# A change to a kernel

A Trainium2 kernel in raw Bass. Each change is traced through the code before it is run; then its result is given, and at the end why.

## The inputs

From the reference program:

~~~python
D_MODEL = 1024
BATCH = 1
SEQ = 1024
DEPTH = 1
DEC_BATCH = 8
DEC_SEQ = 16
PAST_LEN = 256
CHUNK = 64
HEAD_DIM = 64
D_MIX = D_MODEL
D_FOX = D_MIX // 4
H_FOX = D_FOX // HEAD_DIM
D_BAND = D_MIX // 4
H_BAND = D_BAND // HEAD_DIM
D_LRU = D_MIX // 2
LRU_BLOCKS = 8
LRU_BW = D_LRU // LRU_BLOCKS
LRU_CONV = 4
RGLRU_C = 8.0
BAND_PREV = 8
BAND_LEN = (BAND_PREV + 1) * CHUNK
BAND_KEEP = BAND_PREV * CHUNK
REL_CLIP = 128
N_REL = REL_CLIP + CHUNK
D_FF = 3 * D_MODEL
FFN_CONV = 3
FOX_QBLOCK = 128
RMS_EPS = 1e-6
NEG_INF = -1e30
ATTN_SCALE = HEAD_DIM ** -0.5
SPLIT_SIZES = (D_FOX, D_FOX, D_FOX, H_FOX, D_LRU, D_LRU, D_BAND, D_BAND, D_BAND)
N_IN = 3 * D_FOX + H_FOX + 2 * D_LRU + 3 * D_BAND
kernel_name = 'hybrid_streaming_encoder_step'
~~~

The reference program's inputs, by name, type and shape:

~~~text
x_prompt: float32 [1, 1024, 1024]
x_sample: float32 [8, 16, 1024]
cache_fox_k: float32 [1, 8, 256, 4, 64]
cache_fox_v: float32 [1, 8, 256, 4, 64]
cache_fox_logf: float32 [1, 8, 256, 4]
cache_band_k: float32 [1, 8, 256, 4, 64]
cache_band_v: float32 [1, 8, 256, 4, 64]
state_lru_h: float32 [1, 8, 512]
state_lru_conv: float32 [1, 8, 3, 512]
state_ffn_conv: float32 [1, 8, 2, 3072]
norm_g: float32 [1, 4, 1024]
w_in: float32 [1, 1024, 2564]
b_forget: float32 [1, 4]
lru_conv_w: float32 [1, 4, 512]
lru_conv_b: float32 [1, 512]
lru_wa: float32 [1, 8, 64, 64]
lru_ba: float32 [1, 512]
lru_wx: float32 [1, 8, 64, 64]
lru_bx: float32 [1, 512]
lru_lambda: float32 [1, 512]
rel_bias: float32 [1, 4, 192]
w_out: float32 [1, 1024, 1024]
w_up: float32 [1, 1024, 6144]
ffn_conv_w: float32 [1, 3, 3072]
ffn_conv_b: float32 [1, 3072]
w_down: float32 [1, 3072, 1024]
~~~

## The kernel

This version passes the check below. Parts that the changes do not touch are left out, as marked.

~~~python
import itertools
from contextlib import ExitStack
import concourse.bass as bass
from concourse import mybir
F32 = mybir.dt.float32
F32R = mybir.dt.float32r
BF16 = mybir.dt.bfloat16
ALU = mybir.AluOpType
ACT = mybir.ActivationFunctionType
AX = mybir.AxisListType
P = 128
D = 1024
KD = D // P
SEQ = 1024
NPT = SEQ // P
NS, TS = 8, 16
T = SEQ + NS * TS
NT = T // P
CW = T // 3
PAST = 256
CHUNK, HD = 64, 64
# ... lines 22 to 28 left out
PW = CW
HALF = SEQ // 2
HT = HALF // P
KH = KD // 2
# ... lines 33 to 36 left out
QS = -(HD ** -0.5)
# ... lines 38 to 40 left out
LH = LCONV - 1
LPAD = LH + SEQ + NS * (LH + TS)
LW = LPAD - LH
FH = FCONV - 1
# ... lines 45 to 57 left out
def unit_half(w, u, half):
    n = KD // 2 * (FVW if u == FV else DH)
    return w[:, 2048 * (u % 3) + half * n:2048 * (u % 3) + (half + 1) * n]
def unit_of(w, u):
    width = FVW if u == FV else DH
    return w[:, 2048 * (u % 3):2048 * (u % 3) + KD * width].rearrange("p (k c) -> p k c", k=KD)
MIX_OF_X = [0, 1, 6, 7]
def projection_outputs():
    outs = []
    for u, (kind, _) in enumerate(UNITS):
        first = {"x": 2 * (u - 1), "y": 2 * (u - 3)}.get(kind, 0)
        if kind != "bk":
            outs += [(kind, u, first + c) for c in range(3 if kind in KV else 2)]
    for j, after in enumerate(GATES_AFTER):
# ... lines 72 to 75 left out
OUTS = projection_outputs()
NO = len(OUTS)
# ... lines 78 to 80 left out
def attention_steps():
# ... lines 82 to 95 left out
    units = pairs_of("kf") + with_turns(among_fox, fox) + with_turns(among_band, band)
# ... lines 97 to 99 left out
STEPS = attention_steps()
NSTEP = len(STEPS)
NUNIT = NSTEP // 2
REAL = [n for n, st in enumerate(STEPS) if st[0][0] != "k"]
# ... lines 104 to 106 left out
KEY_TURNS = [n for n, st in enumerate(STEPS) if st[0] == "kt"]
FIRST = {kind: min(n for n in REAL if STEPS[n][0] == kind) for kind in ("pf", "sf", "pb", "sb")}
LAST = {kind: max(n for n in REAL if STEPS[n][0] == kind) for kind in ("pf", "sf", "pb", "sb")}
# ... lines 110 to 120 left out
def key_blocks(step):
    if step[0] == "pf":
        return 0, step[2] + 1
    first = max(0, step[2] - 4)
    return first, step[2] - first + 1
# ... lines 126 to 155 left out
B_CHAIN, B_P2, B_P3, B_S, B_P5, B_P4, B_ST = range(7)
FIRST_G1, FIRST_V1, FIRST_S, FIRST_G2, FIRST_V2 = 0, 1, 2, 3, 7
S1, S2, S4, GATE, S3, VAL, W11 = range(1, 8)
SUM1, SUM2, SUM4, SUM3 = range(1, 5)
def split_count(j, name):
    if isinstance(j, int) and j == 0:
# ... lines 162 to 167 stand in the diff
STATES_AT, STATE_ROWS_AT = range(4, 10), range(8, 14)
X1_BACK_AT = range(8, 8 + 2 * NT, 2)
LAST_STEPS = range(NSTEPS_D - 4, NSTEPS_D)
DOWN_STEPS = []
# ... lines 172 to 180 left out
        self.eng, self.sem, self.base, self.n = eng, sem, 0, 0
# ... lines 182 to 185 left out
def encoder_step(nc, i, o):
    with ExitStack() as ctx:
        def sb(name, shape, dt=F32, stack=ctx):
            return stack.enter_context(nc.sbuf_tensor(name, shape, dt))
        def sem(name):
            return ctx.enter_context(nc.semaphore(name))
# ... lines 192 to 199 left out
        with ExitStack() as s:
            act_hi = sb("act_hi", [P, KD, T], F32R, s)
            act_lo = sb("act_lo", [P, KD, T], F32R, s)
# ... lines 203 to 218 left out
        sb("region_a", [P, 2 * KD * T])
# ... lines 220 to 256 left out
        with ExitStack() as s:
            mix_r = sb("mix_r", [P, KD, T], F32R, s)
        mix = sb("mix", [P, KD, T])
# ... lines 260 to 274 left out
        with ExitStack() as s:
            sb("probs_gap", [P, 2 * 2048], F32, s)
            early_hi = sb("early_hi", [P, KD, P], F32R, s)
            early_lo = sb("early_lo", [P, KD, P], F32R, s)
# ... lines 279 to 301 left out
        PS = ctx.enter_context(nc.psum_tensor("PS", [P, 8, 512], F32))
# ... lines 303 to 305 left out
        rel_dram = nc.dram_tensor("rel_scratch", [P, H * 384], F32, kind="Internal")
        f_dram = nc.dram_tensor("f_scratch", [DFF, T], F32, kind="Internal").ap()
        kv_dram = {k + "_scr": nc.dram_tensor(k + "_scratch", [T, DH], F32, kind="Internal").ap() for k in ("bk", "bv")}
# ... lines 309 to 333 left out
        EPSC = 32
# ... lines 335 to 354 left out
        hi_ready = sem("hi_ready")
        lo_ready = sem("lo_ready")
        raw_loaded = [sem("raw_loaded0"), sem("raw_loaded1")]
        w_hi_ready = sem("w_hi_ready")
        w_lo_ready = sem("w_lo_ready")
# ... lines 360 to 365 stand in the diff
        decay_ready = sem("decay_ready")
        root_ready = sem("root_ready")
        lru_done = sem("lru_done")
        lam_exp = sem("lam_exp")
        lam_ready = sem("lam_ready")
# ... lines 371 to 400 left out
        scores_ready = sem("scores_ready")
        scores_used = [sem("scores_used0"), sem("scores_used1")]
# ... lines 403 to 481 left out
        def wait_fk_used(eng, t):
# ... lines 483 to 485 left out
            else:
                eng.wait_ge(out_used, j + 1)
# ... lines 488 to 491 left out
        def mix_parts(i):
            t = W_OUT_ORDER[i]
            cols = slice(t * P, (t + 1) * P)
            if i == 0:
                return mix[:, :, cols], early_hi[:, :, :], early_lo[:, :, :]
            return mix[:, :, cols], act_hi[:, :, cols], act_lo[:, :, cols]
        def ring(r, tiles, spare):
            assert COUNT[FIRST["pb"]] % 4 == 0 and NREAL % 4 == 0
            assert all(STEPS[n][0] == "pb" and STEPS[n][2] == 0 for n in REAL[NREAL - 4:])
# ... lines 501 to 515 left out
        def keys_of(n):
            st = STEPS[n]
            if st[0] == "kt":
                return kt_s[:, 2 * st[1]:2 * st[1] + 2, :, :].rearrange("p b t c -> p (b t c)"), 1024
            cols, w = (slice(0, SEQ), SEQ) if st[1] < 2 else (slice(SEQ, T), P)
            return (kt_f if st[0] == "kf" else kt_b)[:, st[1] % 2, cols], w
        def up_weight(name, part):
            if name == "s2":
                return mix_r[:, KH * part:KH * (part + 1), SEQ:T]
            if name[0] == "s":
                return s_split[:, ("s1", "s3", "s4").index(name), part, :, :]
# ... lines 527 to 545 left out
        def turned_y2(i):
            b0 = 6 if i == NT - 1 else 4
# ... lines 548 to 554 left out
        def first_keys(n):
            assert NO % 2 == 1 and STEPS[n] == ("kf", n)
            if n < 2:
                return PS[:, (6, 4)[n]:(8, 6)[n], :].rearrange("p b c -> p (b c)")
            return PS[:, 3, (n - 2) * P:(n - 1) * P]
        def turned_x(t):
            b0 = 6 - 2 * (t % 2)
# ... lines 562 to 564 left out
        def _(sp):
# ... lines 566 to 571 left out
            def load_half(r, dst, src):
                if r >= 2:
                    sp.wait_ge(w_lo_ready, r - 1)
                sp.dma_start(dst, src).then_inc(raw_loaded[r % 2], 16)
# ... lines 576 to 593 left out
            sp.wait_ge(out_done, NO)
# ... lines 595 to 632 left out
            def load_next_up(j):
                if isinstance(j, int) and j == 0:
                    sp.wait_ge(up_lo_ready, split_count(0, GATE))
# ... lines 636 to 638 left out
                sp.wait_ge(up_lo_ready, split_count(j, VAL))
# ... lines 640 to 648 left out
            def load_down(n):
                tiles, k = divmod(n, FT)
                if n == 0:
                    sp.wait_ge(up_lo_ready, split_count(FT - 1, GATE))
                    sp.wait_ge(sums_ready, sum_count(FT - 1, SUM3))
                elif n == 1:
                    sp.wait_ge(up_lo_ready, split_count(FT - 1, VAL))
# ... lines 656 to 685 left out
        def _(pool):
# ... lines 687 to 707 left out
            for slot, row, src in loads:
                pool.dma_start(chan_rows[row:row + src.shape[0], slot, :], src).then_inc(chan_loaded, 16)
            assert len(loads) == 12
            step(pool.memset(gate_w[:, :, :, :], 0.0))
            for k, name in enumerate(("lru_wa", "lru_wx")):
                src = i[name][0].rearrange("(j two) d e -> two d j e", two=2)
# ... lines 714 to 717 left out
            for s, lot in enumerate(STORES):
                pool.wait_ge(out_used, KV_OUTS[s] + 1)
                for name, t0, n, c in lot:
                    dst = kv_dram.get(name)
                    if dst is None:
                        dst = kv_out[name]
# ... lines 724 to 755 left out
            pool.wait_ge(out_done, last_output(NU - 2) + 1)
            pool.dma_start(cum_b[:, :, :], cum_dram.rearrange("(a h) c -> a h c", a=1).to_broadcast([P, H, SEQ]))\
                .then_inc(cum_loaded, 16)
            pool.wait_ge(out_done, NO)
# ... lines 760 to 766 left out
            pool.wait_ge(scores_ready, 4)
# ... lines 768 to 776 left out
            for b2 in range(2):
                for h in range(H):
                    src = bass.AP(rel_dram, 127 + h * 384, [[pitch - 1, TS], [1, P + TS]])
                    row = 64 * b2 + TS * h
                    pool.dma_start(band_bias_s[row:row + TS, P:SK], src).then_inc(rel_skewed, 16)
            def load_cache_k(name):
                src = i[name][0].rearrange("b (k p) h d -> p b k (h d)", p=P)
                for half, dst in enumerate((cache_k_low, cache_k_high)):
                    pool.dma_start(dst[:, :, :, :], src[:, 4 * half:4 * half + 4]).then_inc(cache_k_loaded, 16)
            def load_cache_v(name):
                src = i[name][0].rearrange("b (k p) h d -> p b k (h d)", p=P)
                for half in range(2):
                    pool.dma_start(cache_v[:, 4 * half:4 * half + 4, :, :], src[:, 4 * half:4 * half + 4])\
# ... lines 790 to 793 left out
            pool.wait_ge(scores_ready, KEY_TURNS[NS // 2 - 1] + 1)
# ... lines 795 to 797 left out
            def fourth_operand(i):
                t, n = W_OUT_ORDER[i] % HT, seconds_until(i + 1)
                pool.wait_ge(t_summed, n)
                left = mix[:, KH:KD, t * P:(t + 1) * P]
                pool.tensor_tensor(left, mix[:, KH:KD, HALF + t * P:HALF + (t + 1) * P], left, ALU.subtract)\
# ... lines 803 to 811 left out
            def first_sums(j):
                pool.wait_ge(up_gate_loaded, j * 16 + 16)
                pool.wait_ge(up_val_loaded, j * 16 + 16)
                if isinstance(j, int) and j == 1:
# ... lines 816 to 822 left out
            def last_sums(j):
                if isinstance(j, int) and j == 1:
# ... lines 825 to 829 left out
                if isinstance(j, int) and j == 1:
# ... lines 831 to 833 left out
                pool.wait_ge(up_lo_ready, split_count(j, GATE))
# ... lines 835 to 846 left out
        def _(act):
            step = Chain(act, act_step)
            def norm_hi(t):
                act.wait_ge(x_turned, t + 1)
                act.activation(act_hi[:, :, t * P:(t + 1) * P], turned_x(t), ACT.Copy).then_inc(hi_ready, 1)
            def split_hi(r, dst):
                act.wait_ge(raw_loaded[r % 2], 16 * (r // 2 + 1))
                act.activation(dst, raw_half(r), ACT.Copy).then_inc(w_hi_ready, 1)
            def split_unit_half(u, half):
                split_hi(2 * u + half, unit_half(w_hi_all, u, half))
            def take_fk(t):
# ... lines 858 to 862 left out
                else:
                    act.wait_ge(out_done, j + 1)
                act.activation(stage[:, j % 2, c, :], PS[:, t % 4, 0:DH], ACT.Copy)\
                   .then_inc(fk_used if c < 2 else out_used, 1)
            act.wait_ge(eps_ready, 1)
            act.activation(stat[:, TMP:TMP + 1], stat[:, EPSC:EPSC + 1], ACT.Sqrt)
            for t in range(NT):
# ... lines 870 to 875 left out
                act.activation(stat[:, RM0 + t:RM0 + t + 1], stat[:, SS0 + t:SS0 + t + 1], ACT.Sqrt,
                               scale=1.0 / D, bias=stat[:, EPSC:EPSC + 1]).then_inc(rms_ready, 1)
# ... lines 878 to 885 left out
            norm_hi(NT - 1)
            for t in range(NT - 3, NT):
                take_fk(t)
            def split_unit(u):
                if u >= 3:
# ... lines 891 to 896 stand in the diff
                banks = PS[:, 3 * (n % 2):3 * (n % 2) + 3, :]
                if n < NFK:
                    pass
                elif kind == "x":
                    act.wait_ge(out_done, n + 1)
                    act.activation(mix[:, MIX_OF_X[j], :].rearrange("p (b c) -> p b c", b=3), banks[:, :, 0:CW],
                                   ACT.Copy).then_inc(out_used, 1)
                    if j == 0:
                        act.wait_ge(chan_turned, 1)
                        act.activation(chan[:, 0:4, :].rearrange("p s c -> p (s c)"), PS[:, 6, :], ACT.Copy)\
                           .then_inc(chan_ready, 1)
                        act.activation(chan[:, 4:6, :].rearrange("p s c -> p (s c)"), PS[:, 7, 0:256], ACT.Copy)\
                           .then_inc(chan_ready, 1)
                        act.wait_ge(lam_exp, 1)
                        act.activation(stat[:, TMP + LT:TMP + 2 * LT], stat[:, TMP:TMP + LT], ACT.Exp, scale=-1.0)\
                           .then_inc(lam_exp_ready, 1)
                elif kind == "y":
                    act.wait_ge(out_done, n + 1)
                    act.activation(mix[:, 2 + j, :].rearrange("p (b c) -> p b c", b=3), banks[:, :, 0:CW],
                                   ACT.Gelu_apprx_tanh).then_inc(out_used, 1)
                elif kind in ("gate_r", "gate_i"):
# ... lines 918 to 921 left out
                    act.wait_ge(out_done, n + 1)
# ... lines 923 to 925 left out
                    act.activation((gate_r, gate_i)[g][:, :].rearrange("p (b c) -> p b c", b=3),
                                   banks[:, :, 0:LW // 3], ACT.Sigmoid, bias=lru_const(5 + g, j)).then_inc(out_used, 1)
                    if g:
                        act.wait_ge(out_used, n + 1)
                        if j == 0:
                            act.wait_ge(lam_ready, 2)
                        step(act.activation(xpad[:, 0:LW], gate_r[:, :], ACT.Tanh, scale=stat[:, SP4 + j:SP4 + j + 1]))
                        act.activation(gate_r[:, :], gate_r[:, :], ACT.Exp, scale=stat[:, SP8 + j:SP8 + j + 1])\
                           .then_inc(decay_ready, 1)
                        act.activation(xpad[:, 0:LW], xpad[:, 0:LW], ACT.Sqrt).then_inc(root_ready, 1)
                elif kind in KV:
                    act.wait_ge(out_done, n + 1)
                    for part in range(2 if kind == "bv" else 1):
                        if staged >= 2:
                            act.wait_ge(stage_stored[staged % 2], 16 * stores_until(staged % 2, staged - 2))
                        ins = act.activation(stage[:, staged % 2, :, :], banks[:, :, DH * part:DH * (part + 1)], ACT.Copy)
                        staged += 1
                    if kind == "fv":
                        ins = act.activation(logf[:, 3 * j:3 * j + 3, :], banks[:, :, DH:FVW], ACT.Copy)
# ... lines 945 to 950 stand in the diff
                    if kind == "fq" and j == 0:
                        act.wait_ge(state_turned, 1)
                        act.activation(state_rows[0:36, :], PS[0:36, 7, :], ACT.Copy).then_inc(rows_ready, 1)
                        act.wait_ge(fa_arg_ready, 1)
                        act.activation(stat[:, TMP + 72:TMP + 108], stat[:, TMP + 36:TMP + 72], ACT.Exp, scale=-1.0)\
# ... lines 956 to 959 left out
                if n + 1 == NO or OUTS[n + 1][0] not in ("gate_r", "gate_i"):
# ... lines 961 to 963 left out
            def widths(n):
                st = STEPS[n]
                return SK if st[0][0] == "s" else P * key_blocks(st)[1]
            def turned_back(r):
# ... lines 968 to 976 left out
                w = 3 * P if STEPS[n][0][0] == "s" else widths(n)
                act.activation(probs_t_of(r)[:, 0:w], PS[:, 4:6, :].rearrange("p b c -> p (b c)")[:, 0:w], ACT.Copy)\
                   .then_inc(probs_t_ready, 1)
            def exponent(n):
                r = COUNT[n]
                act.wait_ge(scores_used[n % 2], n // 2 + 1)
# ... lines 983 to 994 stand in the diff
            def out_split(q):
                if q == 0:
                    act.wait_ge(scores_ready, LAST["sb"] + 1)
                if q == 6:
# ... lines 999 to 1005 stand in the diff
                if is_real(m + 1):
                    exponent(2 * (m + 1) + 1)
                if is_real(m):
                    turned_back(COUNT[2 * m + 1])
                if is_real(m + 2):
                    exponent(2 * (m + 2))
                elif m + 2 < NUNIT:
                    take_keys(2 * (m + 2) + 1)
# ... lines 1014 to 1018 left out
            act.wait_ge(scores_ready, NSTEP)
# ... lines 1020 to 1024 left out
            def part_hi(source, dst):
                return act.activation(dst, source, ACT.Copy)
# ... lines 1027 to 1030 left out
            def gate_hi(j):
                act.wait_ge(up_gate_loaded, j * 16 + 16)
                part_hi(raw[:, 0, :], up_w[:, 0, :]).then_inc(up_hi_ready, 1)
# ... lines 1034 to 1041 left out
            def h2_half(i):
# ... lines 1043 to 1045 left out
                if t < NPT:
                    k0, k1 = (0, KD) if not is_second(i) else (KH, KD) if is_left(t) else (0, KH)
                    act.activation(mix[:, k0:k1, c0:c0 + P], turned[:, k0:k1, :], ACT.Copy).then_inc(h2_kept, 1)
                act.activation(act_hi[:, :, c0:c0 + P], turned, ACT.Copy).then_inc(h2_hi, 1)
            def down_hi(n):
                if n >= 4:
                    act.wait_ge(step_done, n - 3)
                elif n == 0:
                    act.wait_ge(p5_done, FT - 1)
                elif n == 2:
                    act.wait_ge(p7_done, FT - 1)
                elif n == 3:
                    act.wait_ge(s_done, FT)
                act.wait_ge(dw_loaded[n % 2], 16 * (n // 2 + 1))
                act.activation(down_weight(n, 0), raw[:, n % 2, :], ACT.Copy).then_inc(dw_hi_ready, 1)
                act.wait_ge(f_loaded[n % 2], 16 * (n // 2 + 1))
                act.activation(f_split[:, n % 4, 0, :], f_loaded_into(n), ACT.Copy).then_inc(f_hi_ready, 1)
            def take_bank(done, count, bank, out, copied):
                act.wait_ge(done, count)
                act.activation(out, PS[:, bank, :], ACT.Copy).then_inc(copied, 1)
            gate_left, gate_right = gate_pad[:, FH:FH + HALF], gate_pad[:, FH + HALF:FH + SEQ]
            val_left, val_right = val_sum[:, 0:HALF], val_sum[:, HALF:SEQ]
            def sample_rows(j, bank):
                act.wait_ge(s_done, j + 1)
                if not (isinstance(j, int) and j == 0):
                    act.wait_ge(s_turned, j)
                act.activation(s_rows[:, :], PS[:, bank, 0:2 * P], ACT.Copy).then_inc(s_taken, 1)
            def sample_gate(j):
                act.wait_ge(s_turned, j + 1)
                act.activation(gate_pad[:, FH + SEQ:].rearrange("p (b c) -> p b c", b=NS)[:, :, FH:],
                               PS[:, B_ST, 0:P].rearrange("p (b c) -> p b c", b=NS), ACT.Copy).then_inc(gate_evac, 1)
            def up_tile(j, first=False, last=False):
                if first:
# ... lines 1079 to 1082 left out
                if first:
                    act.wait_ge(fconv_ready, 1)
                else:
                    gelu(j - 1)
                take_bank(p1_done, j, B_CHAIN, gate_left, p1_copied)
                if first:
                    sum_hi(1, "s3", SUM3)
                    t_operand_hi("t3")
# ... lines 1091 to 1104 stand in the diff
                sample_gate(j)
                if last:
                    down_hi(1)
                    gelu(j)
                else:
# ... lines 1110 to 1113 left out
            for t in range(NT):
# ... lines 1115 to 1123 left out
                if t == NT - 1:
                    gate_hi(0)
                step(act.activation(x1[:, :], PS[:, s0:s0 + 2, :].rearrange("p b c -> p (b c)"), ACT.Square,
                                    accum_out=stat[:, SS1 + t:SS1 + t + 1]))
                act.activation(stat[:, SS1 + t:SS1 + t + 1], stat[:, SS1 + t:SS1 + t + 1], ACT.Sqrt, scale=1.0 / D,
# ... lines 1129 to 1137 left out
                act.activation(stat[:, SS2 + t:SS2 + t + 1], stat[:, SS2 + t:SS2 + t + 1], ACT.Sqrt, scale=1.0 / D,
                               bias=stat[:, EPSC:EPSC + 1]).then_inc(x1_sq, 1)
            h2_half(NT - 1)
            sample_rows(0, FIRST_S)
# ... lines 1142 to 1147 left out
            gate_hi(1)
# ... lines 1149 to 1152 left out
            up_tile(1, first=True)
# ... lines 1154 to 1156 left out
            def ffn_rows_out(c):
                act.wait_ge(ffn_turned, c + 1)
                act.activation(ffn_rows[0:18, c * 512:(c + 1) * 512], PS[0:18, 6 + c % 2, :], ACT.Copy)\
                   .then_inc(ffn_rows_ready, 1)
            def square_out(t):
# ... lines 1162 to 1166 left out
                b0 = down_banks(t)
                step(act.activation(square3[:, :], PS[:, b0:b0 + 2, :].rearrange("p b c -> p (b c)"), ACT.Square,
                                    accum_out=stat[:, SS3 + t:SS3 + t + 1]))
                act.activation(stat[:, SS3 + t:SS3 + t + 1], stat[:, SS3 + t:SS3 + t + 1], ACT.Sqrt, scale=1.0 / D,
# ... lines 1171 to 1187 left out
            act.activation(stat[:, SS3 + NT - 1:SS3 + NT], stat[:, SS3 + NT - 1:SS3 + NT], ACT.Sqrt, scale=1.0 / D,
                           bias=stat[:, SS3 + NT:SS3 + NT + 1]).then_inc(f_sq, 1)
        @block.vector
        def _(dve):
# ... lines 1192 to 1238 left out
            def lru_conv(j):
                x = mix[:, MIX_OF_X[j], :]
                dve.wait_ge(out_used, OUTS.index(("x", 1 + j // 2, j)) + 1)
# ... lines 1242 to 1256 left out
            def lru_scan(j):
# ... lines 1258 to 1266 left out
                first = SEQ + LH
                y = mix[:, 2 + j, :]
                dve.wait_ge(out_used, OUTS.index(("y", 3 + j // 2, j)) + 1)
                dve.tensor_tensor(y[:, 0:SEQ], y[:, 0:SEQ], xconv[:, 0:SEQ], ALU.mult)
                ys_ = y[:, SEQ:T].rearrange("p (b c) -> p b c", b=NS)
                last = first + (NS - 1) * pitch
                dve.tensor_tensor(ys_[:, 0:NS - 1, :], ys_[:, 0:NS - 1, :],
                                  xconv[:, first:last].rearrange("p (b c) -> p b c", c=pitch)[:, :, 0:TS], ALU.mult)
                dve.tensor_tensor(ys_[:, NS - 1, :], ys_[:, NS - 1, :], xconv[:, last:last + TS], ALU.mult)
                dve.tensor_copy(lru_state[:, j, 0:1], xconv[:, SEQ - 1:SEQ])
                dve.tensor_copy(lru_state[:, j, 1:9], xconv[:, first + TS - 1:last + TS:pitch]).then_inc(lru_done, 1)
# ... lines 1278 to 1297 left out
            dve.wait_ge(out_used, OUTS.index(("fv", FV, 2)) + 1)
# ... lines 1299 to 1316 left out
            def spread_queries(tile0):
                dve.wait_ge(q_blocks_zero, 1)
                for h in range(H):
                    t, rows = h // 2, slice(64 * (h % 2), 64 * (h % 2) + 64)
                    last = dve.tensor_copy(q_blocks[rows, :, t, TS * h:TS * (h + 1)],
                                           mix[rows, tile0 + t, SEQ:T].rearrange("p (b c) -> p b c", b=NS))
# ... lines 1323 to 1348 left out
                step(dve.tensor_scalar(band_bias_s[:, P:SK], band_bias_s[:, P:SK], -1.0, None, ALU.mult))
                step(dve.tensor_copy(band_bias_s[:, 0:P], band_bias_s[:, P:P + 1].to_broadcast([P, P])))
            def take_scores(n):
                st, s = STEPS[n], n % 2
                src = PS[:, 2 * s:2 * s + 2, :].rearrange("p b c -> p (b c)")
                dve.wait_ge(scores_ready, n + 1)
                if st[0] == "kf":
                    dst, _ = keys_of(n)
                    dve.tensor_copy(dst, first_keys(n)).then_inc(scores_used[s], 1)
                    return
                if st[0][0] == "k":
                    dst, w = keys_of(n)
                    dve.tensor_copy(dst, src[:, 0:w]).then_inc(scores_used[0], 1)
                    return
                r = COUNT[n]
                if r == 0:
# ... lines 1365 to 1367 left out
                elif st[0] == "sb":
                    w, bias = SK, band_bias_s[:, :]
                elif st[0] == "pf":
# ... lines 1371 to 1377 left out
                dve.tensor_tensor_reduce(out=probs_of(r)[:, 0:w], in0=src[:, 0:w], in1=bias, scale=1.0, scalar=START,
                                         op0=ALU.add, op1=ALU.min,
                                         accum_out=stat[:, RMIN + r % 4:RMIN + r % 4 + 1]).then_inc(scores_used[s], 1)
            def normalise(r):
                st, s, p_r = STEPS[REAL[r]], r % 2, probs_of(r)
# ... lines 1383 to 1396 left out
            def take_output(v):
                st, bank = STEPS[REAL[2 * v]], 6 + v % 2
                dve.wait_ge(att_out, v + 1)
                if st[0][0] == "s":
                    tile0 = 0 if st[0] == "sf" else 6
                    c0 = SEQ + 2 * TS * st[1]
                    dve.tensor_copy(
                        mix[:, tile0:tile0 + 2, c0:c0 + 4 * TS].rearrange("p t (s x) -> p s t x", s=2),
                        PS[:, bank, 0:P].rearrange("p (s t x) -> p s t x", s=2, t=2)).then_inc(att_out_used, 1)
                else:
                    hp, q = st[1] // 2, st[2]
                    dve.tensor_copy(mix[:, (0 if st[0] == "pf" else 6) + hp, q * P:(q + 1) * P],
                                    PS[:, bank, 0:P]).then_inc(att_out_used, 1)
            def mix_lo(i):
# ... lines 1411 to 1417 stand in the diff
                if is_real(m + 1):
                    normalise(COUNT[2 * (m + 1)])
                if m + 2 < NUNIT:
                    take_scores(2 * (m + 2))
                if is_real(m + 2):
# ... lines 1423 to 1449 left out
            def gate_lo(j):
                dve.wait_ge(up_hi_ready, split_count(j, GATE))
                subtract(up_w[:, 1, :], raw[:, 0, :], up_w[:, 0, :]).then_inc(up_lo_ready, 1)
            def val_lo(j):
                dve.wait_ge(up_hi_ready, split_count(j, VAL))
# ... lines 1455 to 1466 left out
            def token_sums(i):
# ... lines 1468 to 1470 left out
                left = mix[:, 0:KH, t * P:(t + 1) * P]
                right = mix[:, 0:KH, HALF + t * P:HALF + (t + 1) * P]
                low = mix[:, KH:KD, HALF + t * P:HALF + (t + 1) * P]
# ... lines 1474 to 1478 left out
                else:
                    step(dve.tensor_tensor(left, turned[:, 0:KH, :], left, ALU.subtract))
                    dve.tensor_tensor(low, turned[:, KH:KD, :], left, ALU.subtract)
                    dve.tensor_tensor(right, turned[:, KH:KD, :], right, ALU.subtract).then_inc(t_summed, 1)
            for t in range(NT):
# ... lines 1484 to 1487 left out
                if t == NT - 1:
                    gate_lo(0)
# ... lines 1490 to 1510 left out
            def down_lo(n):
                dve.wait_ge(dw_hi_ready, n + 1)
                subtract(down_weight(n, 1), raw[:, n % 2, :], down_weight(n, 0)).then_inc(down_lo_ready, 1)
                dve.wait_ge(f_hi_ready, n + 1)
                subtract(f_split[:, n % 4, 1, :], f_loaded_into(n), f_split[:, n % 4, 0, :]).then_inc(down_lo_ready, 1)
# ... lines 1516 to 1525 left out
            def right_rest(j):
                dve.wait_ge(p3_done, j)
                dve.wait_ge(right_summed, j)
                dve.tensor_tensor(gate_right, gate_right, PS[:, B_P3, :], ALU.add).then_inc(gate_summed, 1)
# ... lines 1530 to 1536 left out
            def convolve(j):
                dve.wait_ge(gate_evac, j + 1)
                if isinstance(j, int) and j == 0:
# ... lines 1540 to 1553 left out
            def make_f(j):
                dve.wait_ge(gelu_ready, j + 1)
                if isinstance(j, int) and j == 0:
# ... lines 1557 to 1561 left out
                first = SEQ + FH
                dve.tensor_tensor(f_out[:, SEQ:T - TS].rearrange("p (b c) -> p b c", c=TS),
                                  PS[:, B_ST, P:2 * P - TS].rearrange("p (b c) -> p b c", c=TS),
                                  gate_conv[:, first:first + (NS - 1) * fpitch]
# ... lines 1566 to 1570 left out
            def up_tile(j, first=False, last=False):
                if not first:
                    val_sums(j - 1)
                val_lo(j)
                if first:
                    sum_lo(1, "s3", S3, SUM3)
                    t_operand_lo("t3", 3)
                else:
                    dve.wait_ge(f_stored, j * 16 - 16)
                make_f(j - 1)
                history(j)
                left_sum(j)
# ... lines 1583 to 1597 stand in the diff
            token_sums(NT - 2)
            h2_low(NT - 1)
            token_sums(NT - 1)
            dve.memset(gate_pad[:, 0:FH], 0.0)
            history(0)
            sum_lo(1, "s1", S1, SUM2)
            dve.wait_ge(t4_ready, HT)
            sum_lo(1, "s2", S2, SUM4)
            gate_lo(1)
# ... lines 1607 to 1609 left out
            sum_lo(1, "s4", S4, SUM4)
            up_tile(1, first=True)
# ... lines 1612 to 1620 left out
            down_lo(1)
            def finish(t):
                dve.wait_ge(f_sq, t + 1)
                inv, b0 = stat[:, SS3 + t:SS3 + t + 1], down_banks(t)
# ... lines 1625 to 1628 left out
                for cols in last_columns(t):
                    w = cols.stop - cols.start
                    ins = dve.scalar_tensor_tensor(
                        y_tmp[:, t % 2, cols],
                        PS[:, b0 + cols.start // 512:b0 + cols.stop // 512, :].rearrange("p b c -> p (b c)"), inv,
# ... lines 1634 to 1638 left out
            for n in range(NSTEPS_D):
# ... lines 1640 to 1644 left out
                if n >= 2:
                    down_lo(n)
# ... lines 1647 to 1653 left out
        def _(pe):
# ... lines 1655 to 1658 left out
            def channels_out(banks, w, width=P, chunks=range(3), passes=range(3)):
                for n in passes:
                    wp, ap = ((0, 0), (0, 1), (1, 0))[n]
                    for k in range(KD):
# ... lines 1663 to 1669 stand in the diff
                pe.wait_ge(y_ready, t + 1)
                if t >= 2:
                    pe.wait_ge(lo_ready, t - 1)
                for k in range(KD):
                    last = turn(turned_x(t)[:, k, :], y_in[:, t % 2, k * P:(k + 1) * P])
                last.then_inc(x_turned, 1)
            def fk_tile(t):
# ... lines 1677 to 1681 left out
                for m, (ap, wp) in enumerate(((0, 0), (0, 1), (1, 0))):
                    for k in range(KD):
                        last = pe.matmul(bank_cols(t % 4, DH), acts[ap][:, k, t * P:(t + 1) * P], w0[wp][:, k, :],
                                         start=(m == 0 and k == 0), stop=(m == 2 and k == KD - 1))
                last.then_inc(fk_done if t % 3 < 2 else out_done, 1)
            def first_fk(half, m):
                ap, wp = ((0, 0), (0, 1), (1, 0))[m]
                for k in range(4 * half, 4 * half + 4):
                    last = pe.matmul(bank_cols(0, DH), acts[ap][:, k, 0:P],
                                     unit_of((w_hi_all, w_lo_all)[wp], 0)[:, k, :],
                                     start=(half == 0 and m == 0 and k == 0), stop=(half == 1 and m == 1 and k == KD - 1))
# ... lines 1693 to 1717 left out
            def turn_first_keys():
                pe.wait_ge(out_used, NO - 1)
                pe.wait_ge(cache_cum_ready, 2)
                pe.wait_ge(k_loaded, 32)
                for n in range(4):
                    for b, c in enumerate(range(NPT) if n < 2 else [NPT]):
                        last = turn(first_keys(n)[:, b * P:(b + 1) * P], k_rows[:, c, (n % 2) * P:(n % 2 + 1) * P])
                    last.then_inc(scores_ready, 1)
            seen = {0}
            w_units = [unit_of(w, 0) for w in (w_hi_all, w_lo_all)]
            for n, (kind, u, j) in enumerate(OUTS):
                if n < NFK:
                    continue
                b0 = 3 * (n % 2)
                if n == NFK:
                    wait_fk_used(pe, 7)
                pe.wait_ge(out_used, n - 1)
                if u is not None and u not in seen:
                    seen.add(u)
                    pe.wait_ge(w_lo_ready, 2 * u + 2)
                    w_units = [unit_of(w, u) for w in (w_hi_all, w_lo_all)]
# ... lines 1739 to 1747 stand in the diff
                    for m, (ap, wp) in enumerate(((0, 0), (0, 1), (1, 0))):
                        for k in range(KD):
                            for c in range(3):
                                t = 3 * j + c
                                width = {"fk": DH, "fv": FVW, "bv": 2 * DH}[kind]
                                moving = w_units[wp][:, k, :, :] if kind == "bv" else w_units[wp][:, k, :]
                                last = pe.matmul(bank_cols(b0 + c, width), acts[ap][:, k, t * P:(t + 1) * P],
                                                 moving, start=(m == 0 and k == 0), stop=(m == 2 and k == KD - 1))
                elif kind in ("gate_r", "gate_i"):
                    pe.wait_ge(conv_ready, j + 1)
                    pe.wait_ge(gate_w_loaded, 64)
                    for c in range(3):
                        last = pe.matmul(bank_cols(b0 + c, LW // 3), gate_w[:, int(kind == "gate_i"), j, :],
                                         xconv[:, c * (LW // 3):(c + 1) * (LW // 3)], start=True, stop=True)
                last.then_inc(out_done, 1)
# ... lines 1763 to 1781 left out
            def turn_keys(n):
                st, s = STEPS[n], n % 2
                pe.wait_ge(scores_used[s], n // 2)
                if STEPS[n] == ("kb", 0):
# ... lines 1786 to 1803 left out
                last.then_inc(scores_ready, 1)
            def prompt_scores(m):
                kind, h, q = STEPS[2 * m]
                fox, t = kind == "pf", h // 2
                kt, tile = (kt_f, t) if fox else (kt_b, 6 + t)
                k0, nk = key_blocks(STEPS[2 * m])
                chunks = [(b, min(4, nk - 4 * b)) for b in range((nk + 3) // 4)]
                for s in range(2):
                    pe.wait_ge(scores_used[s], m)
                    if fox:
                        b, n_b = chunks[-1]
                        pe.matmul(PS[:, 2 * s + b, (n_b - 1) * P:n_b * P], ident_b[:, :], cmask_b[:, :],
                                  start=True, stop=True)
                for b, n_b in chunks:
                    masked = fox and b == len(chunks) - 1
                    c0 = (k0 + 4 * b) * P
                    for s in range(2):
                        rows = slice(64 * s, 64 * s + 64)
                        last = pe.matmul(PS[:, 2 * s + b, 0:n_b * P], mix[rows, tile, q * P:(q + 1) * P],
                                         kt[rows, t, c0:c0 + n_b * P], start=not masked, stop=True,
                                         skip_group_check=masked)
                        if b == len(chunks) - 1:
                            last.then_inc(scores_ready, 1)
            def sample_scores(n):
                st, s = STEPS[n], n % 2
                fox, p = st[0] == "sf", st[1]
                kt = kt_f if fox else kt_b
                pe.wait_ge(scores_used[s], n // 2)
# ... lines 1832 to 1848 left out
                last.then_inc(scores_ready, 1)
            def scores(m):
                kind = STEPS[2 * m][0]
                if kind[0] == "p":
                    prompt_scores(m)
                elif kind[0] == "s":
# ... lines 1855 to 1859 left out
            def turn_probs(r):
                st = STEPS[REAL[r]]
# ... lines 1862 to 1868 left out
            def values(v):
                n = REAL[2 * v]
                st, bank = STEPS[n], 6 + v % 2
# ... lines 1872 to 1892 left out
                else:
                    new = v_f if st[0] == "sf" else v_b
                    for s in range(2):
                        turned = probs_t_of(2 * v + s)
                        new_probs = turned[:, 2 * P:3 * P].rearrange("p (b h c) -> p b h c", b=2, h=H)
                        for t in range(2):
                            c0 = 64 * s + 32 * t
                            for b2 in range(2):
                                b = 2 * (st[1] + s) + b2
                                for k in range(2):
                                    for g in range(2):
                                        col = k * P + 64 * b2 + TS * (2 * t + g)
                                        pe.matmul(PS[64 * g:64 * g + 64, bank, c0 + TS * b2:c0 + TS * (b2 + 1)],
                                                  cache_v[:, b, k, t * P + HD * g:t * P + HD * (g + 1)],
                                                  turned[:, col:col + TS], start=(s, t, b2, k) == (0, 0, 0, 0),
                                                  stop=False, skip_group_check=True)
                            for g in range(2):
                                last = pe.matmul(PS[64 * g:64 * g + 64, bank, c0:c0 + 2 * TS],
                                                 new[:, NPT, t * P + HD * g:t * P + HD * (g + 1)],
                                                 new_probs[:, :, 2 * t + g, :], start=False, stop=True,
                                                 skip_group_check=True)
# ... lines 1914 to 1917 left out
            def early_product(n):
                for piece in range(early_done[0], early_done[0] + n):
# ... lines 1920 to 1922 left out
                    if piece == 6:
                        pe.wait_ge(scores_used[0], NUNIT)
# ... lines 1925 to 1935 left out
            pe.wait_ge(out_used, NO)
# ... lines 1937 to 1976 left out
            def product(bank, weight, moving, start=True, stop=True):
                for m, (wp, xp) in enumerate(((0, 0), (0, 1), (1, 0))):
                    for k in range(KH):
                        last = pe.matmul(PS[:, bank, :], up_weight(weight, wp)[:, k, :], moving(xp)[:, k, :],
                                         start=start and m == 0 and k == 0, stop=stop and m == 2 and k == KH - 1,
                                         skip_group_check=bank == B_CHAIN)
# ... lines 1983 to 1999 left out
            def up_tile(j, first=False):
                pe.wait_ge(up_lo_ready, split_count(j, GATE))
# ... lines 2002 to 2018 left out
                if first:
                    pe.wait_ge(up_lo_ready, split_count(1, S4))
                product(B_P3, "s4", h2_block(KH, HALF)).then_inc(p3_done, 1)
                pe.wait_ge(up_lo_ready, split_count(j, VAL))
                sample_product(B_S)
                pe.wait_ge(u2_copied, j)
                if first:
                    pe.wait_ge(up_lo_ready, split_count(1, S3))
# ... lines 2027 to 2036 left out
            pe.wait_ge(up_lo_ready, split_count(0, GATE))
            product(FIRST_G1, "w12", h2_block(KH, 0), start=False).then_inc(g1_done, 1)
            pe.wait_ge(up_lo_ready, split_count(0, VAL))
# ... lines 2040 to 2135 left out
~~~

## The check

Each version is built for the chip and then run in the instruction-level simulator with its race detector on. The run must end, and the outputs must be finite and agree with the reference within bounds. A version can fail by a data race, a semaphore race, a deadlock, NaN or inf, wrong values, a read of memory that it has not written, or a refusal by the build. The simulator fills memory that was never written with NaN and refuses most reads of bytes that still belong to an earlier tile.

## Change 1, to the kernel above

~~~diff
--- before.py
+++ after.py
@@ -162,6 +162,8 @@
         return {W11: 1, GATE: 2, VAL: 3}[name]
     if isinstance(j, int) and j == 1:
         return 3 + {S1: 1, S2: 2, GATE: 3, S4: 4, VAL: 5, S3: 6}[name]
+    if isinstance(j, int) and j == 2:
+        return 9 + {GATE: 1, S1: 2, S2: 3, S4: 4, S3: 5, VAL: 6}[name]
     return j * 6 + (name - 3)
 def sum_count(j, n):
     return j * 4 + (n - 4)
@@ -360,6 +362,8 @@
         gate_w_loaded = sem("gate_w_loaded")
         out_done = sem("out_done")
         out_used = sem("out_used")
+        act_hi_free = sem("act_hi_free")
+        last_chunks = sem("last_chunks")
         conv_ready = sem("conv_ready")
         fk_done = sem("fk_done")
         fk_used = sem("fk_used")
@@ -891,6 +895,14 @@
                     act.wait_ge(out_done, last_output(u - 3) + 1)
                 for half in range(2):
                     split_unit_half(u, half)
+            def take_keys(n):
+                dst, w = keys_of(n)
+                act.wait_ge(scores_ready, n + 1)
+                if n == 1:
+                    act.wait_ge(act_hi_free, 1)
+                src = first_keys(n) if STEPS[n][0] == "kf" else PS[:, 2:4, :].rearrange("p b c -> p (b c)")[:, 0:w]
+                act.activation(dst, src, ACT.Copy)\
+                   .then_inc(scores_used[1], 1)
             split_unit(2)
             staged, pending = NFK, []
             for n, (kind, u, j) in enumerate(OUTS):
@@ -945,6 +957,15 @@
                     ins.then_inc(out_used, 1)
                 elif kind in ("fq", "bq"):
                     act.wait_ge(conv_ready, LT)
+                    if n == NO - 1:
+                        take_keys(1)
+                        for c in range(2):
+                            act.wait_ge(last_chunks, c + 1)
+                            act.activation(mix[:, 7, c * CW:(c + 1) * CW], banks[:, c, 0:CW], ACT.Copy, scale=QS)
+                        act.wait_ge(out_done, NO)
+                        act.activation(mix[:, 7, 2 * CW:3 * CW], banks[:, 2, 0:CW], ACT.Copy, scale=QS)\
+                           .then_inc(out_used, 1)
+                        continue
                     act.wait_ge(out_done, n + 1)
                     act.activation(mix[:, (0 if kind == "fq" else 6) + j, :].rearrange("p (b c) -> p b c", b=3),
                                    banks[:, :, 0:CW], ACT.Copy, scale=QS).then_inc(out_used, 1)
@@ -983,12 +1004,6 @@
                 p_r = probs_of(r)[:, 0:widths(n)]
                 act.activation(p_r, p_r, ACT.Exp, scale=-1.0, bias=stat[:, RMIN + r % 4:RMIN + r % 4 + 1],
                                accum_out=stat[:, RSUM + r % 4:RSUM + r % 4 + 1]).then_inc(exp_ready, 1)
-            def take_keys(n):
-                dst, w = keys_of(n)
-                act.wait_ge(scores_ready, n + 1)
-                src = first_keys(n) if STEPS[n][0] == "kf" else PS[:, 2:4, :].rearrange("p b c -> p (b c)")[:, 0:w]
-                act.activation(dst, src, ACT.Copy)\
-                   .then_inc(scores_used[1], 1)
             def mix_hi(i):
                 source, hi, _ = mix_parts(i)
                 act.activation(hi, source, ACT.Copy).then_inc(hi_ready, 1)
@@ -999,7 +1014,6 @@
                     act.wait_ge(probs_turned, NREAL - 4)
                 split_hi(R_OUT + q, out_half((w_hi, wx_hi), q))
             assert not is_real(0) and not is_real(1)
-            take_keys(1)
             for m in range(NUNIT):
                 if is_real(m):
                     turned_back(COUNT[2 * m])
@@ -1091,14 +1105,18 @@
                     t_operand_hi("t4")
                     gelu(0)
                 take_bank(p6_done, j, B_CHAIN, gate_right, u2_copied)
+                if first:
+                    sample_rows(j, B_S)
+                    gate_hi(j + 1)
                 if not last:
                     sum_hi(j + 1, "s1", SUM1)
                     sum_hi(j + 1, "s2", SUM2)
                     sum_hi(j + 1, "s4", SUM4)
-                sample_rows(j, B_S)
+                if not first:
+                    sample_rows(j, B_S)
                 if last:
                     down_hi(0)
-                else:
+                elif not first:
                     gate_hi(j + 1)
                 act.wait_ge(f_ready, j)
                 take_bank(p7_done, j, B_CHAIN, val_right, u3_copied)
@@ -1411,7 +1429,7 @@
                 source, hi, lo = mix_parts(i)
                 dve.wait_ge(hi_ready, NT + i + 1)
                 subtract(lo, source, hi).then_inc(lo_ready, 1)
-            dve.wait_ge(out_done, NO)
+            dve.wait_ge(act_hi_free, 1)
             for n in (0, 2, 3):
                 take_scores(n)
             for m in range(NUNIT):
@@ -1583,15 +1601,20 @@
                 if first:
                     t_operand_lo("t4", 4)
                 right_sum(j)
+                if first:
+                    right_rest(j)
+                    gate_lo(j + 1)
                 if not last:
                     sum_lo(j + 1, "s1", S1, SUM2)
-                right_rest(j)
+                if not first:
+                    right_rest(j)
                 if not last:
                     sum_lo(j + 1, "s2", S2, SUM4)
                     sum_lo(j + 1, "s4", S4, SUM4)
+                if last:
+                    down_lo(0)
+                elif not first:
                     gate_lo(j + 1)
-                else:
-                    down_lo(0)
                 convolve(j)
                 if not last:
                     sum_lo(j + 1, "s3", S3, SUM3)
@@ -1663,7 +1686,8 @@
                         for c in chunks:
                             last = pe.matmul(PS[0:width, banks + c, 0:CW], w(wp, k),
                                              acts[ap][:, k, c * CW:(c + 1) * CW],
-                                             start=(n == 0 and k == 0), stop=(n == 2 and k == KD - 1))
+                                             start=(n == 0 and k == 0), stop=(n == passes[-1] != 0 and k == KD - 1),
+                                             skip_group_check=len(passes) < 3)
                 return last
             pe.wait_ge(consts_ready, 2)
             def turn_x(t):
@@ -1739,9 +1763,12 @@
                     if kind == "bv":
                         w_units = [w[:, 0:4096].rearrange("p (s k c) -> p k s c", s=2, k=KD) for w in (w_hi_all, w_lo_all)]
                 if (kind, j) == ("bq", 1):
-                    channels_out(b0, lambda part, k: w_units[part][:, k, P:2 * P], passes=(0, 1))
+                    channels_out(b0, lambda part, k: w_units[part][:, k, P:2 * P], passes=(0, 2)).then_inc(act_hi_free, 1)
                     turn_first_keys()
-                    last = channels_out(b0, lambda part, k: w_units[part][:, k, P:2 * P], passes=(2,))
+                    for c in range(3):
+                        last = channels_out(b0, lambda part, k: w_units[part][:, k, P:2 * P], chunks=(c,), passes=(1,))
+                        if c < 2:
+                            last.then_inc(last_chunks, 1)
                 elif kind in ("x", "y", "fq", "bq"):
                     last = channels_out(b0, lambda part, k: w_units[part][:, k, (j % 2) * P:(j % 2 + 1) * P])
                 elif kind in KV:
~~~

### Trace

1. The hunks in order.
 - `split_count`: a table for integer j == 2 (values 10 to 15).
 - New semaphores `act_hi_free` and `last_chunks`.
 - `take_keys` moves earlier on ACT and gains a wait for n == 1.
 - The last output (`n == NO - 1`) is taken in three chunks from banks 0, 1 and 2 into `mix[:, 7, ...]`.
 - The old `take_keys` and its call before the unit loop are removed.
 - ACT `up_tile`: in the first tile `sample_rows` and `gate_hi(j + 1)` precede the s1, s2 and s4 splits.
 - DVE: `wait_ge(out_done, NO)` becomes `wait_ge(act_hi_free, 1)`.
 - DVE `up_tile`: in the first tile `right_rest` and `gate_lo(j + 1)` come earlier.
 - `channels_out`: new `stop` and `skip_group_check`.
 - PE ("bq", 1): passes (0, 2), then the key transposes, then pass 1 chunk by chunk.

2. Does the new count table match the producers? For j = 1 the last value is S3 = 9. In `up_tile(1, first=True)` DVE now runs `gate_lo(2)`, then s1, s2, s4, `convolve`, s3, and the next tile begins with `val_lo(2)`. That gives GATE 10, S1 11, S2 12, S4 13, S3 14, VAL 15, which equals the table. The ACT order is gate, s1, s2, s4, so `up_hi_ready` has the same order up to S4. The line for ACT's s3 of tile 2 is left out.

3. Does a consumer of tile 2 lose a wait? PE waits `split_count(j, GATE)` and waits for S4 only `if first`. With integer 2 the count would be 10, and s1, s2 and s4 would be uncovered. With a runtime j the formula is 2*6 + 1 = 13, at which S4 and everything before it are done. The repeated `isinstance(j, int)` tests point to a runtime j after the peeled tiles, but the loop line itself is left out. With runtime j, S3 and VAL also evaluate to 14 and 15, the true counts. No failure is shown here.

4. Can `gate_hi(2)` overwrite weights still in use? It writes `up_w[:, 0, :]` after `sample_rows(1)`, which waits `s_done` >= 2. PE issues `sample_product(B_S)` after the P3 product and the VAL wait, and matmuls complete in program order, so PE's uses of the gate weight before that point are finished. This is the same guard as before.

5. Is there a cycle in the first tile? ACT waits `s_done` 2. PE reaches the sample product after `up_lo_ready` 7 and 8, both written by DVE before `right_rest(1)`. PE's `u2_copied` wait comes after the sample product, and ACT copies that bank before `sample_rows`. DVE `right_rest(1)` needs `p3_done` 1, which PE issues before the sample product. DVE `gate_lo(2)` needs ACT's `gate_hi(2)`, which waits on those and on `up_gate_loaded`. The printed lines show no cycle.

6. Does the accumulation survive the reordering? For passes (0, 2), `start` is true at n == 0, k == 0, and `stop` is true at n == 2, k == 7. Pass 1 has start False and stop True, so it adds to banks 0 to 2. The Trainium skill's PSUM page says that `last_mm` has no observable effect on hardware, so the early stop loses nothing, and `skip_group_check` is set. A default `range(3)` has last element 2, as before. The three products are hi·hi, `w_lo`·`act_hi` and `w_hi`·`act_lo`, each once.

7. Do the key transposes touch banks 0 to 2? NO is odd, so n = NO - 1 is even and `b0` is 0. `first_keys` puts step 0 in banks 6 and 7, step 1 in banks 4 and 5, and steps 2 and 3 in bank 3. Banks 3 to 5 were drained, by `pe.wait_ge(out_used, NO - 1)`. The accumulating banks are untouched.

8. Are the ACT chunks ordered? Chunk 0 of pass 1 ends with `last_chunks` 1 and chunk 1 with 2, and the last ends with `out_done` NO. ACT waits 1, 2 and NO and reads bank c, while PE writes later banks only. Destination columns are 0:384, 384:768 and 768:1152. The `conv_ready` >= LT wait stays ahead of the overwrite of `mix[:, 7]`. PE needs `out_used` NO only after the last increment. This place closes.

9. Is `kt_f` free at `act_hi_free`? The increment sits on the last matmul of passes (0, 2), the last reader of `act_hi`. Pass 1 still reads `act_lo`. The aliasing lines of `region_a` are left out, so whether the destinations lie wholly in `act_hi` cannot be formed. ACT's key copy has the same wait. No failure is shown.

10. What else did DVE's removed `out_done` wait order? It held every key copy on DVE until all four transposes and the last pass had finished. Now DVE runs `for n in (0, 2, 3): take_scores(n)`, each behind `dve.wait_ge(scores_ready, n + 1)`. For n = 0 it waits 1 and reads banks 6 and 7; PE is then on banks 4 and 5 or later. That is disjoint.

11. For n = 2 DVE waits `scores_ready` >= 3 and reads `PS[:, 3, 0:P]`. PE's very next instruction after that third increment is step 3's transpose into `PS[:, 3, P:2 * P]`. Does anything make it wait? In `turn_first_keys` the waits all stand before `for n in range(4)`; none stands between n = 2 and n = 3. On the other side DVE waits only for 3, while step 3's increment is 4. So a TensorE write and a VectorE read fall in bank 3, all four quadrants, with disjoint columns and no order.

12. Do disjoint columns save it? The Trainium skill's PSUM page says that the two engines collide on the same bank and quadrant even at disjoint columns, and asks for guarding by bank. The overlap in time is plausible but not certain: DVE first copies 1024 columns for n = 0, while PE turns eight blocks for n = 1 and one for n = 2. If DVE's copy ends late, step 3 has finished; if PE is slower, DVE reads just as step 3 starts. No semaphore selects between these.

13. Does step 3's own read collide? It waits for 4, and PE then writes banks 0 to 2. Step 1 on ACT reads banks 4 and 5, apart from bank 3. Pool's `out_done` NO wait is unchanged, so its loads stay behind pass 1.

14. Weighing: the count table, the accumulation and the chunked take hold on the printed lines. The one fault that the code shows is the unordered pair in bank 3, opened when DVE's `out_done` wait became `act_hi_free`. It is possible rather than certain on every schedule, and depends on the race detector judging by bank. The forecast is a data race of the bank-conflict kind, with substantial room for a pass.

Verdict before the run: it fails with a data race (chance of passing: 47 in 100).

### Result

The version failed with a data race.

~~~text
PsumBankConflict: PSUM bank conflict (core 0): DVE READ(PS) and the earlier PE WRITE(PS) both use PSUM bank 3, partitions 0-31, and nothing orders them: the earlier instruction is PE instruction #1623 and engine DVE is only synchronized with PE instructions through #1622.
Prior Instruction I-5559 :  PE Matmult out=[dt.float32@PS_set+1664:[[4096, 128], [1, 128]]] in=[dt.float32@ident_set:[[128, 128], [1, 128]], dt.float32@k_rows_set+2176:[[2304, 128], [1, 128]]] start_tensor_calc=True stop_tensor_calc=True is_transpose=True tile_size=(128, 128) tile_position=(0, 0)  update:S[scores_ready]++1
Current Instruction I-2392 : DVE TensorCopy wait:S[scores_ready]>=3 out=[dt.float32@kt_f_set+1024:[[2304, 128], [1, 128]]] in=[dt.float32@PS_set+1536:[[4096, 128], [1, 128]]]  update:S[scores_used0]++1
~~~

## Trying a fix

Step 11 found it: the message's PE #1623 is step 3's transpose at PS+1664, and DVE's copy of PS+1536 waits `scores_ready` >= 3, only through #1622. The n = 2 copy must wait for 4; the other printed key copies read banks that PE has left.

~~~diff
--- before.py
+++ after.py
@@ -1370,5 +1370,5 @@
                 st, s = STEPS[n], n % 2
                 src = PS[:, 2 * s:2 * s + 2, :].rearrange("p b c -> p (b c)")
-                dve.wait_ge(scores_ready, n + 1)
+                dve.wait_ge(scores_ready, 4 if n == 2 else n + 1)
                 if st[0] == "kf":
                     dst, _ = keys_of(n)
~~~

The fourth increment belongs to step 3's transpose, so both bank 3 copies follow both writes, and PE then uses banks 0 to 2. PE has no wait between the third and fourth increments, so no cycle arises. The risk is a second fault that this one hid: the key destinations' overlap with `act_lo`, or the early gate split with its count table, rests partly on left-out lines. A pass is likelier than not. Chance of passing: 77 in 100.

The patched version passed the check.

The pass confirms that waiting for the fourth increment orders step 2's copy behind both writes of bank 3; the patched version was not run on a chip. This cures the fault and gives up only the overlap of that copy with step 3's transpose. The other hunks passed together with it, and none was tested alone.

## Why change 1 failed

Before the change, `dve.wait_ge(out_done, NO)` protected these lines: PE makes that last increment after all of `turn_first_keys()`, so the four key transposes were finished before DVE copied any keys. The deciding rule is in the Trainium skill's PSUM page: two engines must be kept in order by bank and quadrant, whatever the columns. On a chip, an overlap can end with status 1004 and wrong read data.

The trace in hindsight. The forecast was right, and steps 11 and 12 decided it; both hold. Step 12's doubt whether the accesses overlap in time does not matter to the checker, which asks only for order; whether they would overlap on a chip was not tested. Step 14's doubt whether the detector judges by bank is settled: it does. Step 2 is inexact in one place: DVE's next tile calls `val_sums(j - 1)`, whose body is left out, before `val_lo(j)`. Steps 2, 3 and 9 rested on left-out lines: ACT's s3 line, the loop after the peeled tile, and the aliasing of `region_a`. The patched version keeps those lines, so its pass supports these steps in the simulator.

To carry over. When a late, broad wait is replaced by an earlier one, list every PSUM bank that the consumer reads and check that every access by another engine to that bank and quadrant, not only to the columns read, is still ordered before the read or after it.
